# A change to a kernel

A Trainium2 kernel in raw Bass. Each change is traced through the code before it is run; then its result is given, and at the end why.

## The inputs

From the reference program:

~~~python
D_MODEL = 2048
BATCH = 1
SEQ = 256
DEPTH = 2
MIX_WIDTH = D_MODEL
HEAD_DIM = 128
ATTN_WIDTH = MIX_WIDTH // 2
N_HEADS = ATTN_WIDTH // HEAD_DIM
POOL_WIDTH = MIX_WIDTH - ATTN_WIDTH
POOL_WINDOWS = (2, 4, 8, 16)
N_POOL_GROUPS = len(POOL_WINDOWS)
POOL_GROUP = POOL_WIDTH // N_POOL_GROUPS
IN_WIDTH = 3 * ATTN_WIDTH + POOL_WIDTH
DILATED_CONFIGS = ((128, 1), (512, 4), (2048, 16))
Q_BLOCK = 64
ROPE_DIM = HEAD_DIM // 4
ROPE_THETA = 500000.0
D_FF = 4 * D_MODEL
EPS = 1e-6
NEG_BIG = -1e30
kernel_name = "hybrid_dilated_attn_multiscale_pool_encoder"
_drawn_inputs = setup_inputs
def setup_inputs(seed: int = 0) -> dict:
    key = jax.random.key(seed)
    ks = jax.random.split(key, 16)
    f32 = jnp.float32
    def gain(k, n):
        return 1.0 + 0.05 * jax.random.normal(k, (DEPTH, n), f32)
    x = jax.random.normal(ks[0], (BATCH, SEQ, D_MODEL), f32)
    positions = jnp.broadcast_to(jnp.arange(SEQ, dtype=jnp.int32), (BATCH, SEQ))
    return {
        "x": x,
        "positions": positions,
        "g_mix_pre": gain(ks[1], D_MODEL),
        "w_in": jax.random.normal(ks[2], (DEPTH, D_MODEL, IN_WIDTH), f32) * D_MODEL ** -0.5,
        "g_attn_out": gain(ks[3], ATTN_WIDTH),
        "w_pool": jax.random.normal(ks[4], (DEPTH, N_POOL_GROUPS, POOL_GROUP, POOL_GROUP), f32) * POOL_GROUP ** -0.5,
        "pool_scale": 1.0 + 0.1 * jax.random.normal(ks[5], (DEPTH, POOL_WIDTH), f32),
        "g_pool_out": gain(ks[6], POOL_WIDTH),
        "w_out": jax.random.normal(ks[7], (DEPTH, MIX_WIDTH, D_MODEL), f32) * MIX_WIDTH ** -0.5,
        "g_mix_post": gain(ks[8], D_MODEL),
        "g_ffn_pre": gain(ks[9], D_MODEL),
        "w_up": jax.random.normal(ks[10], (DEPTH, D_MODEL, D_FF), f32) * D_MODEL ** -0.5,
        "w_down": jax.random.normal(ks[11], (DEPTH, D_FF, D_MODEL), f32) * D_FF ** -0.5,
        "g_ffn_post": gain(ks[12], D_MODEL),
    }
def setup_inputs(seed=0):
    import zlib
    import numpy as np
    out = dict(_drawn_inputs(seed))
    spreads = {}
    factors = {}
    for name, (base, spread) in spreads.items():
        noise = np.random.default_rng([zlib.crc32(name.encode()), seed]).standard_normal(out[name].shape)
        drawn = base * np.exp(spread * noise) if base else spread * noise
        out[name] = __import__('jax').numpy.asarray(drawn.astype(out[name].dtype))
    for name, factor in factors.items():
        out[name] = (out[name] * factor).astype(out[name].dtype)
    return out
~~~

## The kernel

This version passes the check below. Parts that the changes do not touch are left out, as marked.

~~~python
import numpy as np
import concourse.bass as bass
from concourse import mybir
F32 = mybir.dt.float32
F32R = mybir.dt.float32r
I32 = mybir.dt.int32
ALU = mybir.AluOpType
ACT = mybir.ActivationFunctionType
AX = mybir.AxisListType
P = 128
D = 2048
SEQ = 256
DEPTH = 2
T = SEQ // P
# ... lines 15 to 18 left out
D_FF = 4 * D
ROPE = 32
# ... lines 21 to 23 left out
CH = 512
KT = D // P
PAIRS = 4
FF_GROUPS = D_FF // D
UNITS_A = 8
CHUNKS = D // CH
# ... lines 30 to 36 left out
ACC_F = ACC_B2 + CHUNKS
ACC_LAYER = ACC_F + FF_GROUPS * 2 * CHUNKS
# ... lines 39 to 50 left out
COL_X1, COL_P, COL_A, COL_POST1, COL_X2, COL_POST2 = 0, 2, 4, 6, 8, 10
# ... lines 52 to 62 left out
RING = 2 * PAIRS
# ... lines 64 to 66 left out
SLOTS = 2 * RING
PAIR_HALVES = SLOTS // PAIRS
# ... lines 69 to 77 stand in the diff
    m, e = np.frexp(v)
    return float(np.ldexp(np.trunc(np.ldexp(m, bits)), int(e) - bits))
def build(nc, x_in, positions, g_mix_pre, w_in, g_attn_out, w_pool, pool_scale, g_pool_out,
          w_out, g_mix_post, g_ffn_pre, w_up, w_down, g_ffn_post, out):
    top = [((nc.sbuf_base + 31) // 32) * 32]
    def region(nbytes):
        at = top[0]
        top[0] += (nbytes + 31) // 32 * 32
        assert top[0] <= nc.sbuf_usable_end, top[0]
        return at
    def at(name, shape, dtype, offset):
# ... lines 89 to 95 stand in the diff
    r_h = region(2 * 4 * KT * SEQ)
    h_both = at("h_both", [P, KT, 2, SEQ], F32R, r_h)
    h_hi, h_lo = h_both[:, :, 0, :], h_both[:, :, 1, :]
    qk_hi = at("qk_hi", [P, 2, 2 * SEQ], F32R, r_h)
    qk_lo = at("qk_lo", [P, 2, 2 * SEQ], F32R, r_h + 4096)
    probs = at("probs", [P, 2, T, SEQ], F32, r_h + 8192)
    probs_t = at("probs_t", [P, 2, T, SEQ], F32, r_h + 12288)
    o_sq = at("o_sq", [P, 2 * SEQ], F32, r_h + 16384)
# ... lines 104 to 117 left out
    acc = at("acc", [P, T, D], F32, r_acc)
# ... lines 119 to 131 left out
    r_post = region(4 * D)
    post_row = at("post_row", [P, D], F32, r_post)
    w_pool_s = at("w_pool_s", [P, len(WINDOWS) * 2, GROUP], F32, r_post)
# ... lines 135 to 141 stand in the diff
    t_lo = at("t_lo", [P, 3, CH], F32R, r_qkv + 24 * CH)
    r_s = ((r_qkv + 36 * CH, r_qkv + 40 * CH), (r_qkv + 44 * CH, r_xg), (r_xg + 4 * CH, r_post),
           (r_post + 4 * CH, r_post + 8 * CH))
    s_hi = [at(f"s_hi{n}", [P, 4, P], F32R, hi) for n, (hi, _) in enumerate(r_s)]
    s_sum = [at(f"s_sum{n}", [P, 4, P], F32, low) for n, (_, low) in enumerate(r_s)]
    s_lo = [at(f"s_lo{n}", [P, 4, P], F32R, low) for n, (_, low) in enumerate(r_s)]
    ident = own("ident", [P, P])
    bias = own("bias", [P, T, SEQ])
# ... lines 150 to 161 left out
    rstd = own("rstd", [P, 12])
# ... lines 163 to 176 left out
    t_bank = [nc.alloc_psum_tensor(f"t_bank{n}", [P, CH], F32) for n in range(2)]
    o_bank = nc.alloc_psum_tensor("o_bank", [P, CH], F32)
    ssa_bank = nc.alloc_psum_tensor("ssa_bank", [P, CH], F32)
    sem = nc.alloc_semaphore
# ... lines 181 to 190 left out
    hi_made, lo_made, w_used = sem("hi_made"), sem("lo_made"), sem("w_used")
    acc_done = sem("acc_done")
    acc_free = [sem(f"acc_free{t}") for t in range(T)]
    tb_done = [sem(f"tb_done{n}") for n in range(2)]
    tb_free = [sem(f"tb_free{n}") for n in range(2)]
    x_ready, xg_ready = sem("x_ready"), sem("xg_ready")
# ... lines 197 to 200 left out
    post_ready, last_ready = sem("post_ready"), sem("last_ready")
    third_done = sem("third_done")
# ... lines 203 to 209 stand in the diff
    ident_made, table_step, count_ready, bias_ready = (sem("ident_made"), sem("table_step"),
                                                      sem("count_ready"), sem("bias_ready"))
# ... lines 212 to 226 left out
    def c_cols(c):
        return slice(c * CH, (c + 1) * CH)
    def halves(row):
        return row.rearrange("p (a n) -> p a n", a=2)
    def in_turn(row):
        return row.rearrange("p (a n) -> p n a", a=2)
    def put_back(row):
        return row.rearrange("p (n a) -> p a n", a=2)
    ld = bass.ds
# ... lines 236 to 241 left out
    def result_stands(eng, t, result, hu):
        if t == 0:
            eng.wait_ge(acc_done, result + 1)
        else:
            eng.wait_ge(w_used, RING + PAIRS * hu + PAIRS)
    with nc.Block() as block:
        @block.sync
        def _(sp):
# ... lines 250 to 253 left out
            def load_half(w, l, row, col, hu, which=range(PAIRS), after=0):
                for p in which:
                    sp.wait_ge(lo_made, (hu - after) * PAIRS + p + 1)
                    src = w[ld(l, 1), ld(row + p * 2 * P, 2 * P), ld(col, CH)]
# ... lines 258 to 260 left out
            def load_side(l, row, col, p):
                src = w_down[ld(l, 1), ld(row + p * 2 * P, 2 * P), ld(col, CH)]
# ... lines 263 to 268 left out
            def load_post_row(g, l):
                src = g[ld(l, 1), :].to_broadcast([P, D])
                sp.dma_start(post_row[:, :], src).then_inc(post_row_loaded, 16)
            def load_wide(l, g, j, hu):
# ... lines 273 to 279 stand in the diff
                hu = l * HU_LAYER + HU_F + g * HU_GROUP
                with sp.Fori(0, CHUNKS) as u:
                    load_unit(w_up, l, 0, g * D + u * CH, hu + u * 2)
                load_wide(l, g, 0, hu + 2 * CHUNKS)
                if not last:
                    load_wide(l, g, 1, hu + 2 * CHUNKS + PAIR_HALVES)
                    return
                low = g * D + HALF_W
                for p in range(PAIRS):
                    load_half(w_down, l, g * D, 2 * CH, hu + 12, (p,))
                    sp.wait_ge(w_used, RING + PAIRS * (hu + 2 * CHUNKS))
# ... lines 291 to 342 left out
            for t in range(T):
                for c in range(CHUNKS):
                    sp.wait_ge(x_ready, 16 * DEPTH + t * CHUNKS + c + 1)
                    sp.dma_start(out_rows[t][:, c_cols(c)], x[:, t, c_cols(c)]).then_inc(stored, 16)
            sp.wait_ge(stored, 16 * T * CHUNKS)
        @block.tensor
        def _(pe):
            def pair(t, p, hu, half, hi, lo, k0, bank, first, last, result):
                slot = half * PAIRS + p
                begin, end = first and p == 0, last and p == PAIRS - 1
# ... lines 353 to 356 left out
                for k in range(2):
                    kt = k0 + 2 * p + k
# ... lines 359 to 368 left out
            def unit(hu, result, hi, lo, before=None, tokens_first=False):
                for n in range(4):
                    t, half = (n // 2, n % 2) if tokens_first else (n % 2, n // 2)
# ... lines 372 to 376 left out
            def turned_unit(hu, result, before=None):
                for n in range(4):
                    b, half = n % 2, n // 2
                    if half == 0:
                        pe.wait_ge(acc_free[b], result + 1)
                    for p in range(PAIRS):
                        slot = half * PAIRS + p
# ... lines 384 to 451 left out
            def first_pair(t, s):
                half, p = s // PAIRS, s % PAIRS
# ... lines 454 to 480 left out
            for l in range(DEPTH):
                hu0 = l * HU_LAYER
                a0 = l * ACC_LAYER
# ... lines 484 to 627 left out
                def turn_f(t):
                    pe.wait_ge(f_ready, l * 32 + t + 1)
                    for j in range(4):
                        tr = pe.transpose(t_bank[t][:, h_cols(j)], act_f[:, t, h_cols(j)],
                                          ident[:, :])
                    tr.then_inc(tb_done[t], 1)
                def three(bank, xh, xl, wh, wl, start, stop):
# ... lines 635 to 687 stand in the diff
                                if (t, c) == (1, 1):
                                    mm.then_inc(w_used, 1)
                                elif i == SLOTS - 1 and t == 0:
                                    mm.then_inc(acc_done, 1)
                                elif i == SLOTS - 1:
                                    mm.then_inc(third_done, 1)
                def group(g, first, last):
# ... lines 695 to 707 left out
                    with pe.Fori(2 if first else 0, CHUNKS) as u:
# ... lines 709 to 715 stand in the diff
                        unit(hu + HU_GROUP - 4, r + 2 * CHUNKS - 3, f_hi, f_lo)
                        unit(hu + HU_GROUP - 2, r + 2 * CHUNKS - 1, f_hi, f_lo, down_last, True)
                    else:
                        down_wide(g, 1, hu + 2 * CHUNKS + PAIR_HALVES, r + CHUNKS + 2)
                group(0, True, False)
                with pe.Fori(1, FF_GROUPS - 1) as g:
                    group(g, False, False)
                group(FF_GROUPS - 1, False, True)
        @block.scalar
        def _(act):
            def split_hi(hu, half, which=range(PAIRS)):
                for p in which:
                    act.wait_ge(raw_loaded[p], hu * 16 + 16)
                    act.wait_ge(w_used, hu * PAIRS + p + 1)
                    act.copy(w_hi[:, half * PAIRS + p, :], raw[:, p, :]).then_inc(hi_made, 1)
            def side_hi(n, hu, which=range(PAIRS)):
                for p in which:
                    act.wait_ge(side_loaded[p], 16 * n + 16)
                    act.sem_inc(raw_loaded[p], 16)
                    act.wait_ge(w_used, hu * PAIRS + p + 1)
                    act.copy(w_hi[:, PAIRS + p, :], raw_side[:, p, :]).then_inc(hi_made, 1)
# ... lines 737 to 742 left out
            def stationary_hi(i, dst, slot, k):
                act.wait_ge(xg_ready, i + 1)
                act.copy(dst, xg[:, slot, :].rearrange("p (k n) -> p k n", k=k)).then_inc(st_hi, 1)
# ... lines 746 to 751 left out
            def h_squares(l, h, t, which=range(CHUNKS)):
                for c in which:
                    i = t * CHUNKS + c
                    if l or h:
                        act.wait_ge(x_ready, l * 16 + 8 * h + i + 1)
# ... lines 757 to 762 left out
            def activate(l, t):
                result_stands(act, t, l * ACC_LAYER + ACC_F, l * HU_LAYER + HU_F + 1)
                act.activation(halves(act_f[:, t, :]), put_back(acc_bank[t]), ACT.Relu
                               ).then_inc(acc_free[t], 1)
                act.wait_ge(acc_free[t], 1 + l * ACC_LAYER + ACC_F + 1)
# ... lines 768 to 779 left out
            def take_proj(l, u, t):
                act.wait_ge(rstd_ready, T + l * RS_LAYER + RS_X1 + t + 1)
                result_stands(act, t, l * ACC_LAYER + u, l * HU_LAYER + u * 2 + 1)
                act.mul(halves(proj_out(u, t)), put_back(acc_bank[t]), rstd[:, COL_X1 + t:COL_X1 + t + 1]
                        ).then_inc(acc_free[t], 1)
# ... lines 785 to 822 left out
            for l in range(DEPTH):
                hu0 = l * HU_LAYER
                a0 = l * ACC_LAYER
# ... lines 826 to 911 left out
                def take_mix(t, c):
                    act.wait_ge(rstd_ready, T + l * RS_LAYER + RS_P + 1)
                    result_stands(act, t, a0 + ACC_B1 + c, hu0 + HU_B1 + c)
                    act.mul(halves(acc[:, t, c_cols(c)]), put_back(acc_bank[t]),
                            rstd[:, COL_P + t:COL_P + t + 1]).then_inc(acc_free[t], 1)
                for c in range(CHUNKS):
# ... lines 918 to 922 left out
                    act.activation(o_sq[:, :], o_bank[:, :], ACT.Square).then_inc(o_squared, 1)
# ... lines 924 to 935 left out
                def post_square(base, n, result, t, c):
                    act.wait_ge(acc_free[t], 1 + result + 1)
                    act.wait_ge(sq_done, l * SQ_LAYER + base + n)
                    act.activation(junk[:, :], acc[:, t, ld(c * CH, CH)], ACT.Square,
                                   accum_out=ss_post[:, t, ld(c, 1)]).then_inc(sq_done, 1)
# ... lines 941 to 959 left out
                def f_chunk_hi(t):
                    act.wait_ge(tb_done[t], l * TB_LAYER + TB_F + 1)
                    act.copy(f_out(f_hi, 0, t), t_bank[t][:, :].rearrange("p (k n) -> p k n", k=4)
                             ).then_inc(fhi_made, 1)
                def turned_hi(g, u, b):
                    act.wait_ge(f_ready, l * 32 + g * 8 + u * 2 + b + 1)
                    act.copy(f_part(f_hi, u, b),
# ... lines 967 to 976 stand in the diff
                    act.copy(t_hi[:, :, :], t_sum[:, :, :]).then_inc(t_hi_made, 1)
# ... lines 978 to 984 stand in the diff
                        split_hi(hu + 2, 0, (2, 3))
# ... lines 986 to 988 left out
                    if (u, 0) in SEVEN_UNIT:
                        split_hi(hu + 3, 1, (0, 1, 2))
                        s_rest(g, SEVEN_UNIT.index((u, 0)))
                        split_hi(hu + 3, 1, (3,))
                    elif u < CHUNKS - 1:
                        split_hi(hu + 3, 1)
# ... lines 995 to 1001 stand in the diff
                        h_first_unit(l, 1, hu)
                        split_hi(hu + 2, 0)
                        f_chunk_hi(0)
                        split_hi(hu + 3, 1, (0, 1, 2))
# ... lines 1006 to 1034 stand in the diff
                            post_square(SQ_F, ff_order(t, c), r + c, t, c)
                    c = 2
# ... lines 1037 to 1040 left out
                    if l < DEPTH - 1:
# ... lines 1042 to 1057 left out
        def _(dve):
            def split_lo(hu, half, which=range(PAIRS), src=raw):
                for p in which:
                    dve.wait_ge(hi_made, hu * PAIRS + p + 1)
                    slot = half * PAIRS + p
                    dve.tensor_tensor(w_lo[:, slot, :], src[:, p, :],
                                      w_hi[:, slot, :].bitcast(F32), ALU.subtract
                                      ).then_inc(lo_made, 1)
            def scaled(i, slot, bank, g, k):
                dve.wait_ge(st_lo, i + 1)
                dve.tensor_tensor(
                    xg[:, slot, :].rearrange("p (k n) -> p k n", k=k),
                    bank[:, :].rearrange("p (k n) -> p k n", k=k),
                    gain[:, g:g + k, None].to_broadcast([P, k, CH // k]), ALU.mult
                    ).then_inc(xg_ready, 1)
            def mean(col, src):
                dve.tensor_scalar(src, src, 1.0 / D, EPS, ALU.mult, ALU.add,
                                  accum_out=mean_sq[:, col:col + 1]).then_inc(mean_ready, 1)
            def add_posts(l, h, which):
                for i in which:
# ... lines 1078 to 1083 stand in the diff
                    if (t, c) == (0, CHUNKS - 1):
                        dve.wait_ge(last_ready, l * LAST_LAYER + h)
                    elif (l, i) == (DEPTH, 2 * CHUNKS - 1):
# ... lines 1087 to 1090 left out
                    dve.scalar_tensor_tensor(x[:, t, c_cols(c)], part,
                                             rstd[:, col:col + 1], x[:, t, c_cols(c)],
                                             ALU.mult, ALU.add).then_inc(x_ready, 1)
            def last_gain(l, h, t, result):
                c = CHUNKS - 1
                dve.wait_ge(post_row_loaded, l * 32 + 16 * (2 - h))
                dve.wait_ge(acc_free[t], 1 + result + 1)
                dve.tensor_tensor(xg[:, POST_SLOT[h, t, c], :], acc[:, t, c_cols(c)],
                                  post_row[:, c_cols(c)], ALU.mult).then_inc(last_ready, 1)
# ... lines 1100 to 1112 left out
            def squares(l, which):
                for c in which:
                    if l:
                        dve.wait_ge(x_ready, l * 16 + CHUNKS + c + 1)
# ... lines 1117 to 1120 left out
                    part = x[:, 1, c_cols(c)]
# ... lines 1122 to 1146 left out
            dve.memset(rstd[:, :], 1.0).then_inc(setup_done, 1)
            dve.memset(gains_d[:, :, DEPTH, :], 0.0).then_inc(setup_done, 1)
            dve.memset(gains_half[:, :, DEPTH, :], 0.0).then_inc(setup_done, 1)
# ... lines 1150 to 1206 left out
            def other_gains():
                dve.wait_ge(gains_turned, 2)
                half = KT // 2
# ... lines 1210 to 1227 left out
            for l in range(DEPTH):
                hu0 = l * HU_LAYER
                a0 = l * ACC_LAYER
# ... lines 1231 to 1258 left out
                def pool_rows(g):
# ... lines 1260 to 1266 left out
                    for n in range(g + 1):
                        near, far = ((1, 0), (1, 1), (2, 2), (4, 4))[n]
                        lo, hi = lo + near, hi - far
                        nxt = u_sum[n % 2]
# ... lines 1271 to 1273 left out
                    part = pooled_all[:, 2 * g:2 * g + 2, :]
# ... lines 1275 to 1408 left out
                def mixed(t, c):
                    result_stands(dve, t, a0 + ACC_B2 + c, hu0 + HU_B2 + c)
                    dst = halves(acc[:, t, c_cols(c)])
# ... lines 1412 to 1443 left out
                def f_chunk_lo(t):
                    dve.wait_ge(fhi_made, l * 32 + t + 1)
                    dve.tensor_tensor(f_out(f_lo, 0, t),
                                      t_bank[t][:, :].rearrange("p (k n) -> p k n", k=4),
                                      f_out(f_hi, 0, t).bitcast(F32), ALU.subtract
                                      ).then_inc(flo_made, 1)
                def turned_square(g, u, b):
# ... lines 1451 to 1453 left out
                    dve.tensor_reduce(act_f[:, b, :].rearrange("p (k a n) -> p k a n", k=2, a=2),
                                      acc_pair[b][:, :, :].rearrange("p k (s n a) -> p k a n s",
                                                                     s=2, a=2),
                                      AX.X, ALU.add).then_inc(acc_free[b], 1)
                    dve.wait_ge(acc_free[b], 1 + a0 + ACC_F + g * 8 + u + 1)
                    dve.scalar_tensor_tensor(z, z, 0.0, z, ALU.max, ALU.mult
                                             ).then_inc(f_ready, 1)
                def turned_lo(g, u, b):
                    dve.wait_ge(fhi_made, l * 32 + g * 8 + u * 2 + b + 1)
                    dve.tensor_tensor(f_part(f_lo, u, b),
                                      act_f[:, b, :].rearrange("p (k n) -> p k n", k=2),
                                      f_part(f_hi, u, b).bitcast(F32), ALU.subtract
                                      ).then_inc(flo_made, 1)
                def down_sum(g, c, t, first, bank):
                    dst = halves(acc[:, t, ld(c * CH, CH)])
                    over_mean = rstd[:, COL_X2 + t:COL_X2 + t + 1]
                    if first:
                        dve.tensor_scalar(dst, put_back(bank), over_mean, None, ALU.mult
                                          ).then_inc(acc_free[t], 1)
                    else:
                        dve.scalar_tensor_tensor(dst, put_back(bank), over_mean, dst,
                                                 ALU.mult, ALU.add).then_inc(acc_free[t], 1)
# ... lines 1476 to 1479 left out
                def wide_sums(g, j, first):
                    result = a0 + ACC_F + g * 8 + CHUNKS + 2 * j
                    hu = hu0 + HU_F + g * HU_GROUP + 2 * CHUNKS + PAIR_HALVES * j
                    for t in range(T):
                        for c in range(2):
                            if t == 0:
                                dve.wait_ge(acc_done, result + c + 1)
                            elif c == 0:
                                dve.wait_ge(third_done, wide_done(l, g, j))
                            else:
# ... lines 1490 to 1496 stand in the diff
                                      ).then_inc(s_step, 1)
                    dve.tensor_tensor(out[:, 2, :], z[:, 0, h_cols(0)], z[:, 0, h_cols(1)],
                                      ALU.subtract).then_inc(s_step, 1)
                    dve.wait_ge(s_step, no + 2)
                    dve.tensor_tensor(out[:, 1, :], out[:, 0, :], z[:, 0, h_cols(0)], ALU.subtract
                                      ).then_inc(s_step, 1)
                    dve.wait_ge(s_step, no + 3)
# ... lines 1504 to 1518 stand in the diff
                    dve.tensor_tensor(t_sum[:, 0, :], top_r, top_l, ALU.subtract
                                      ).then_inc(t_step, 1)
                    dve.wait_ge(raw_loaded[1], hu * 16 + 16)
                    dve.tensor_tensor(top_r, low_r, top_r, ALU.subtract).then_inc(t_third, 1)
                    dve.wait_ge(t_step, 3 * no + 1)
                    if again:
                        dve.wait_ge(t_used, 3 * no - 1)
                    dve.tensor_tensor(t_sum[:, 1, :], low_r, t_sum[:, 0, :], ALU.subtract
                                      ).then_inc(t_step, 1)
                    dve.wait_ge(t_step, 3 * no + 2)
                    if again:
                        dve.wait_ge(t_used, 3 * no)
                    dve.tensor_tensor(t_sum[:, 2, :], low_l, t_sum[:, 1, :], ALU.subtract
                                      ).then_inc(t_step, 1)
                    split_lo(hu, half, (0, 1))
# ... lines 1534 to 1587 stand in the diff
                            s_rest(g, 1)
                        if first and u > 1:
# ... lines 1590 to 1601 left out
                        if (u, 0) in SEVEN_UNIT:
                            s_rest(g, SEVEN_UNIT.index((u, 0)))
                        if u < CHUNKS - 1:
                            split_lo(hu + u * 2 + 3, 1, (3,))
                        turned_lo(g, u, 1)
                        if (u, 1) in SEVEN_UNIT:
# ... lines 1608 to 1614 stand in the diff
                        f_chunk_lo(0)
                        split_lo(hu + 3, 1)
                        f_chunk_lo(1)
                        for u in range(1, CHUNKS):
                            turned_unit(u)
# ... lines 1620 to 1625 stand in the diff
                    if not last:
                        wide_pair(g, 1, first)
# ... lines 1628 to 1634 stand in the diff
                    narrow_sum(g, c, 1)
                    split_lo(hu + HU_GROUP - 1, 1, (2, 3), raw_side)
                    dve.wait_ge(post_row_loaded, l * 32 + 32)
                    for c in range(CHUNKS - 1):
                        for t in range(T):
                            dve.wait_ge(sq_done, l * SQ_LAYER + SQ_F + ff_order(t, c) + 1)
                            part = acc[:, t, c_cols(c)]
# ... lines 1642 to 1671 left out
        def _(pool):
# ... lines 1673 to 1684 left out
            def post_gain(l, h, t, c):
                pool.wait_ge(sq_done, l * SQ_LAYER + (SQ_F, SQ_B2)[h]
                             + (ff_order, mix_order)[h](t, c) + 1)
                part = acc[:, t, c_cols(c)]
                pool.tensor_tensor(part, part, post_row[:, c_cols(c)], ALU.mult
                                   ).then_inc(post_ready, 1)
            def side_gain(h, t, c, result):
                pool.wait_ge(acc_free[t], 1 + result + 1)
                pool.tensor_tensor(xg[:, POST_SLOT[h, t, c], :], acc[:, t, c_cols(c)],
                                   post_row[:, c_cols(c)], ALU.mult).then_inc(post_ready, 1)
# ... lines 1695 to 1709 left out
            def rope_tables():
                ang, theta_c, r, turns, p1, p2 = (a[:, :, :] for a in rt)
                q = rt_i[:, :, :]
                half = ROPE // 2
# ... lines 1714 to 1723 left out
                for unit in (2.0 ** 20, 2.0 ** 9):
# ... lines 1725 to 1729 left out
                    part = whole - round(whole)
# ... lines 1731 to 1820 left out
def kernel(**inputs):
# ... lines 1822 to 1825 left out
    for name in _INS:
        a = np.ascontiguousarray(inputs[name])
        arrays[f"in_{name}"] = a
        args.append(nc.dram_tensor(f"in_{name}", a.shape, mybir.dt.from_np(a.dtype),
                                   kind="ExternalInput").ap())
# ... lines 1831 to 1834 left out
~~~

## The check

Each version is built for the chip and then run in the instruction-level simulator with its race detector on. The run must end, and the outputs must be finite and agree with the reference within bounds. A version can fail by a data race, a semaphore race, a deadlock, NaN or inf, wrong values, a read of memory that it has not written, or a refusal by the build. The simulator fills memory that was never written with NaN and refuses most reads of bytes that still belong to an earlier tile.

## Change 1, to the kernel above

~~~diff
--- before.py
+++ after.py
@@ -69,9 +69,12 @@
 WIDE_LAYER = 2 * FF_GROUPS - 1
 SEVEN_AT = (0, PAIRS, RING, RING + PAIRS)
 SEVEN_UNIT = ((1, 0), (1, 1), (2, 0), (2, 1))
-K_ORDER = ((4, 5, 0, 1, 6, 7, 2, 3, 8, 9, 12, 13, 10, 11, 14, 15), tuple(range(2 * RING)))
-def seven_no(l, g, n):
-    return (l * FF_GROUPS + g) * len(SEVEN_AT) + n
+K_ORDER = (4, 5, 0, 1, 6, 7, 2, 3, 8, 9, 12, 13, 10, 11, 14, 15)
+SHARED = 4
+def seven_no(l, g, j, n):
+    return ((l * WIDE_LAYER) + g * 2 + j) * len(SEVEN_AT) + n
+def shared_done(l, g, j):
+    return SHARED * (l * WIDE_LAYER + g * 2 + j)
 def wide_done(l, g, j):
     return l * WIDE_LAYER + g * 2 + j + 1
 def trunc_bits(v, bits):
@@ -89,7 +92,10 @@
         return nc.alloc_sbuf_tensor_at(name, shape, dtype, offset=offset)
     def own(name, shape, dtype=F32):
         return at(name, shape, dtype, region(4 * int(np.prod(shape[1:]))))
-    x = own("x", [P, T, D])
+    r_x = region(4 * T * D)
+    x = at("x", [P, T, D], F32, r_x)
+    kept_sums = at("kept_sums", [P, T, SHARED, CH], F32, r_x)
+    x_kept = nc.dram_tensor("x_kept", (DEPTH, T, P, D), F32, kind="Internal").ap()
     raw = own("raw", [P, RAW, 2 * CH])
     w_hi = own("w_hi", [P, RING, 2 * CH], F32R)
     w_lo = own("w_lo", [P, RING, 2 * CH], F32R)
@@ -135,7 +141,6 @@
     r_xg = region(4 * XG_SLOTS * CH)
     xg = at("xg", [P, XG_SLOTS, CH], F32, r_xg)
     rope_tmp = at("rope_tmp", [P, 4, 4, 4, ROPE // 2], F32, r_xg)
-    q_sum = at("q_sum", [P, 4, CH], F32, r_h)
     raw_side = at("raw_side", [P, RAW, 2 * CH], F32, r_h + 16384)
     t_hi = at("t_hi", [P, 3, CH], F32R, r_qkv + 12 * CH)
     t_sum = at("t_sum", [P, 3, CH], F32, r_qkv + 24 * CH)
@@ -203,7 +208,8 @@
     s_step, s_hi_made, s_lo_made = sem("s_step"), sem("s_hi_made"), sem("s_lo_made")
     t_step, t_third = sem("t_step"), sem("t_third")
     t_hi_made, t_lo_made, t_used = sem("t_hi_made"), sem("t_lo_made"), sem("t_used")
-    p_copied, q_step = sem("p_copied"), sem("q_step")
+    shared_free, q_step = sem("shared_free"), sem("q_step")
+    x_saved, x_back = sem("x_saved"), [sem(f"x_back{t}") for t in range(T)]
     f_ready, fhi_made, flo_made = sem("f_ready"), sem("fhi_made"), sem("flo_made")
     setup_done, gains_turned, gains_ready, gain_ready = (sem("setup_done"), sem("gains_turned"),
                                                          sem("gains_ready"), sem("gain_ready"))
@@ -273,7 +279,7 @@
                 for i in range(SLOTS):
                     p = i % PAIRS
                     sp.wait_ge(lo_made, (hu + i // PAIRS) * PAIRS + p + 1)
-                    src = w_down[ld(l, 1), ld(g * D + K_ORDER[j][i] * P, P), ld(j * 2 * CH, 2 * CH)]
+                    src = w_down[ld(l, 1), ld(g * D + K_ORDER[i] * P, P), ld(j * 2 * CH, 2 * CH)]
                     sp.dma_start(raw[:, p, :], src.rearrange("a p c -> p (a c)")
                                  ).then_inc(raw_loaded[p], 16)
             def load_group(l, g, last=False):
@@ -635,53 +641,58 @@
                     pe.matmul(bank, xh, in_turn(wh), start=start, stop=False)
                     pe.matmul(bank, xh, in_turn(wl), start=False, stop=False)
                     return pe.matmul(bank, xl, in_turn(wh), start=False, stop=stop)
-                def seven(g, n, hu, result):
+                def bank_free(t, c, j, result):
+                    pe.wait_ge(acc_free[t], result + (c if j else 1))
+                def seven(g, j, n, hu, result):
                     i = SEVEN_AT[n]
-                    no, s0, s1 = seven_no(l, g, n), i % RING, i % RING + 1
-                    k0, k1 = K_ORDER[0][i], K_ORDER[0][i + 1]
-                    first = n == 0
-                    p_first = first and isinstance(g, int) and g == 0
-                    p_last = isinstance(g, int) and g == FF_GROUPS - 1 and n == len(SEVEN_AT) - 1
+                    no, s0, s1 = seven_no(l, g, j, n), i % RING, i % RING + 1
+                    k0, k1 = K_ORDER[i], K_ORDER[i + 1]
+                    first, end = n == 0, n == len(SEVEN_AT) - 1
                     left, right = c_cols(0), c_cols(1)
                     early, late = h_cols(0), h_cols(1)
                     sh, sl = s_hi[n], s_lo[n]
-                    pe.wait_ge(flo_made, l * 32 + g * 8 + k1 // 2 + 1)
-                    pe.wait_ge(s_lo_made, no + 1)
+                    if j == 0:
+                        pe.wait_ge(flo_made, l * 32 + g * 8 + k1 // 2 + 1)
+                        pe.wait_ge(s_lo_made, (l * FF_GROUPS + g) * len(SEVEN_AT) + n + 1)
+                    if first and not (isinstance(g, int) and l + g + j == 0):
+                        pe.wait_ge(shared_free, shared_done(l, g, j))
                     pe.wait_ge(lo_made, (hu + i // PAIRS) * PAIRS + 2 + RAW)
                     three(ssa_bank[:, :], sh[:, 2, :], sl[:, 2, :], w_hi[:, s0, right],
-                          w_lo[:, s0, right], p_first, p_last)
+                          w_lo[:, s0, right], first, end)
                     three(t_bank[0][:, :], f_hi[:, k0, early], f_lo[:, k0, early], w_hi[:, s0, left],
-                          w_lo[:, s0, left], p_first, p_last).then_inc(w_used, 1)
+                          w_lo[:, s0, left], first, end).then_inc(w_used, 1)
                     if first:
-                        pe.wait_ge(acc_free[0], result + 1)
+                        bank_free(0, 0, j, result)
                     three(acc_pair[0][:, 0, :], f_hi[:, k1, early], f_lo[:, k1, early],
                           w_hi[:, s1, left], w_lo[:, s1, left], first, False)
+                    if first:
+                        bank_free(0, 1, j, result)
                     three(acc_pair[0][:, 1, :], sh[:, 3, :], sl[:, 3, :], w_hi[:, s1, right],
                           w_lo[:, s1, right], first, False).then_inc(w_used, 1)
                     pe.wait_ge(t_lo_made, no + 1)
                     three(t_bank[1][:, :], sh[:, 0, :], sl[:, 0, :], t_hi[:, 0, :], t_lo[:, 0, :],
-                          p_first, p_last).then_inc(t_used, 1)
+                          first, end).then_inc(t_used, 1)
                     three(o_bank[:, :], sh[:, 1, :], sl[:, 1, :], t_hi[:, 1, :], t_lo[:, 1, :],
-                          p_first, p_last).then_inc(t_used, 1)
+                          first, end).then_inc(t_used, 1)
                     if first:
-                        pe.wait_ge(acc_free[1], result + 1)
+                        bank_free(1, 0, j, result)
                     three(acc_pair[1][:, 0, :], f_hi[:, k1, late], f_lo[:, k1, late],
                           t_hi[:, 2, :], t_lo[:, 2, :], first, False).then_inc(t_used, 1)
                 def down_wide(g, j, hu, result):
                     for i in range(SLOTS):
-                        slot, kt = i % RING, K_ORDER[j][i]
-                        if j == 0 and i in SEVEN_AT:
-                            seven(g, SEVEN_AT.index(i), hu, result)
-                        if j == 0 and i - i % 2 in SEVEN_AT:
+                        slot, kt = i % RING, K_ORDER[i]
+                        if i in SEVEN_AT:
+                            seven(g, j, SEVEN_AT.index(i), hu, result)
+                        if i - i % 2 in SEVEN_AT:
                             continue
                         pe.wait_ge(lo_made, (hu + i // PAIRS) * PAIRS + i % PAIRS + 1 + RAW)
                         if j == 0:
                             pe.wait_ge(flo_made, l * 32 + g * 8 + kt // 2 + 1)
                         for t in range(T):
                             for c in range(2):
-                                if i == 0:
-                                    pe.wait_ge(acc_free[t], result + c)
-                                begin = i == 0 if j else i == 2 and (t, c) == (1, 1)
+                                begin = i == 2 and (t, c) == (1, 1)
+                                if begin:
+                                    bank_free(t, c, j, result)
                                 mm = three(acc_pair[t][:, c, :], f_hi[:, kt, h_cols(t)],
                                            f_lo[:, kt, h_cols(t)], w_hi[:, slot, c_cols(c)],
                                            w_lo[:, slot, c_cols(c)], begin, i == SLOTS - 1)
@@ -709,7 +720,7 @@
                         turned_unit(hu + u * 2, r + u)
                     def down_last(n, p):
                         if (n, p) in ((2, 3), (3, 2), (3, 3)) and l < DEPTH - 1:
-                            pe.wait_ge(q_step, 8 * (l + 1))
+                            pe.wait_ge(shared_free, SHARED * WIDE_LAYER * (l + 1))
                             h_turns(l + 1, 0, (0, 1) if n == 2 else (p,))
                     down_wide(g, 0, hu + 2 * CHUNKS, r + CHUNKS)
                     if last:
@@ -967,10 +978,10 @@
                              act_f[:, b, :].rearrange("p (k n) -> p k n", k=2)
                              ).then_inc(fhi_made, 1)
                 def s_rest(g, n):
-                    act.wait_ge(s_step, 4 * seven_no(l, g, n) + 4)
+                    act.wait_ge(s_step, 4 * ((l * FF_GROUPS + g) * len(SEVEN_AT) + n) + 4)
                     act.copy(s_hi[n][:, :, :], s_sum[n][:, :, :]).then_inc(s_hi_made, 1)
-                def seven_hi(g, n, hu, half):
-                    no = seven_no(l, g, n)
+                def seven_hi(g, j, n, hu, half):
+                    no = seven_no(l, g, j, n)
                     act.wait_ge(t_third, no + 1)
                     split_hi(hu, half, (0, 1))
                     act.wait_ge(t_step, 3 * no + 3)
@@ -978,7 +989,7 @@
                     split_hi(hu, half, (2, 3))
                 def turned_unit(g, u, hu):
                     if u == CHUNKS - 1:
-                        seven_hi(g, 0, hu + 2, 0)
+                        seven_hi(g, 0, 0, hu + 2, 0)
                     elif u == 2:
                         split_hi(hu + 2, 0, (0, 1))
                         s_rest(g, 1)
@@ -995,7 +1006,7 @@
                     turned_hi(g, u, 1)
                     if u == CHUNKS - 1:
                         s_rest(g, 3)
-                        seven_hi(g, 1, hu + 3, 1)
+                        seven_hi(g, 0, 1, hu + 3, 1)
                 def group(g, first, last):
                     hu = hu0 + HU_F + g * HU_GROUP
                     if first:
@@ -1006,29 +1017,36 @@
                         activate(l, 1)
                         split_hi(hu + 3, 1, (3,))
                         f_chunk_hi(1)
+                        act.wait_ge(x_ready, l * 16 + 16)
+                        for t in range(T):
+                            act.dma_start(x_kept[l, t], x[:, t, :]).then_inc(x_saved, 16)
                         for u in range(1, CHUNKS):
                             if u > 1:
                                 h_squares(l, 1, u - 2)
                             turned_unit(g, u, hu + u * 2)
                     else:
                         for u in range(CHUNKS):
+                            if last and u == CHUNKS - 1:
+                                act.wait_ge(q_step, 16 * l + 8)
+                                act.dma_start(x[:, 0, :], x_kept[l, 0]).then_inc(x_back[0], 16)
                             turned_unit(g, u, hu + u * 2)
-                    seven_hi(g, 2, hu + 10, 0)
-                    seven_hi(g, 3, hu + 11, 1)
+                    seven_hi(g, 0, 2, hu + 10, 0)
+                    seven_hi(g, 0, 3, hu + 11, 1)
                     if not last:
-                        for n in range(2, 2 * PAIR_HALVES):
-                            split_hi(hu + 8 + n + 2, n % 2)
+                        for n in range(PAIR_HALVES):
+                            seven_hi(g, 1, n, hu + 12 + n, n % 2)
+                        split_hi(hu + 16, 0)
+                        split_hi(hu + 17, 1)
                         return
                     split_hi(hu + 12, 0)
-                    act.wait_ge(t_used, 3 * seven_no(l, g, len(SEVEN_AT)))
+                    act.wait_ge(t_used, 3 * seven_no(l, g, 0, len(SEVEN_AT)))
                     act.dma_start(post_row[:, :], g_ffn_post[ld(l, 1), :].to_broadcast([P, D])
                                   ).then_inc(post_row_loaded, 16)
-                    for k, bank in ((0, t_bank[0]), (1, t_bank[1])):
-                        act.copy(halves(q_sum[:, k, :]), put_back(bank[:, :])).then_inc(p_copied, 1)
                     side_hi(2 * l, hu + 13)
                     split_hi(hu + HU_GROUP - 2, 0)
                     side_hi(2 * l + 1, hu + HU_GROUP - 1)
-                    act.wait_ge(q_step, 8 * (l + 1))
+                    act.wait_ge(q_step, 16 * (l + 1))
+                    act.dma_start(x[:, 1, :], x_kept[l, 1]).then_inc(x_back[1], 16)
                     r = a0 + ACC_F + g * 8 + CHUNKS
                     for c in range(2):
                         for t in range(T):
@@ -1078,6 +1096,8 @@
                     t, c = i // CHUNKS, i % CHUNKS
                     col = (COL_POST2, COL_POST1)[h] + t
                     dve.wait_ge(rstd_ready, l * RS_LAYER + h * (RS_POST1 + T) + t + 1)
+                    if not h and c == 0:
+                        dve.wait_ge(x_back[t], 16 * l)
                     part = acc[:, t, c_cols(c)]
                     if (h, t, c) in POST_SLOT:
                         part = xg[:, POST_SLOT[h, t, c], :]
@@ -1490,7 +1510,7 @@
                                 dve.wait_ge(w_used, RING + PAIRS * (hu + PAIR_HALVES))
                             down_sum(g, 2 * j + c, t, first, acc_pair[t][:, c, :])
                 def s_sums(g, n):
-                    no = 4 * seven_no(l, g, n)
+                    no = 4 * ((l * FF_GROUPS + g) * len(SEVEN_AT) + n)
                     z = act_f[:, SEVEN_UNIT[n][1], :].rearrange("p (k n) -> p k n", k=2)
                     out = s_sum[n]
                     dve.tensor_tensor(out[:, 0, :], z[:, 0, h_cols(1)], z[:, 1, h_cols(1)], ALU.add
@@ -1504,15 +1524,15 @@
                     dve.tensor_tensor(out[:, 3, :], z[:, 1, h_cols(0)], out[:, 1, :], ALU.subtract
                                       ).then_inc(s_step, 1)
                 def s_rest(g, n):
-                    dve.wait_ge(s_hi_made, seven_no(l, g, n) + 1)
+                    dve.wait_ge(s_hi_made, (l * FF_GROUPS + g) * len(SEVEN_AT) + n + 1)
                     dve.tensor_tensor(s_lo[n][:, :, :], s_sum[n][:, :, :],
                                       s_hi[n][:, :, :].bitcast(F32), ALU.subtract
                                       ).then_inc(s_lo_made, 1)
-                def seven_lo(g, n, hu, half):
-                    no = seven_no(l, g, n)
+                def seven_lo(g, j, n, hu, half, between=None):
+                    no = seven_no(l, g, j, n)
                     top_l, top_r = raw[:, 0, c_cols(0)], raw[:, 0, c_cols(1)]
                     low_l, low_r = raw[:, 1, c_cols(0)], raw[:, 1, c_cols(1)]
-                    again = not (isinstance(g, int) and l + g + n == 0)
+                    again = not (isinstance(g, int) and l + g + j + n == 0)
                     if again:
                         dve.wait_ge(t_used, 3 * no - 2)
                     dve.wait_ge(raw_loaded[0], hu * 16 + 16)
@@ -1534,54 +1554,75 @@
                     dve.wait_ge(t_hi_made, no + 1)
                     dve.tensor_tensor(t_lo[:, :, :], t_sum[:, :, :], t_hi[:, :, :].bitcast(F32),
                                       ALU.subtract).then_inc(t_lo_made, 1)
+                    if between is not None:
+                        between()
                     split_lo(hu, half, (2, 3))
-                def combine(which):
-                    q1, q5, q6, q7 = (q_sum[:, k, :] for k in range(4))
+                def shared_sums(g, j, first):
+                    if first and j == 0:
+                        dve.wait_ge(x_saved, 16 * T * (l + 1))
+                    dve.wait_ge(t_used, 3 * seven_no(l, g, j, len(SEVEN_AT)) - 1)
+                    for k, bank in enumerate((ssa_bank, t_bank[0], t_bank[1], o_bank)):
+                        dst = kept_sums[:, 1 - j, k, :]
+                        if first:
+                            dve.tensor_copy(dst, bank[:, :]).then_inc(shared_free, 1)
+                        else:
+                            dve.tensor_tensor(dst, bank[:, :], dst, ALU.add
+                                              ).then_inc(shared_free, 1)
+                def combine(j, which):
+                    q7, q1, q5, q6 = (kept_sums[:, 1 - j, k, :] for k in range(SHARED))
+                    base = 16 * l + 8 * (1 - j)
                     def into(t, c, part):
-                        dst = acc[:, t, c_cols(c)]
-                        dve.scalar_tensor_tensor(dst, part, rstd[:, COL_X2 + t:COL_X2 + t + 1], dst,
+                        dst = halves(acc[:, t, c_cols(2 * j + c)])
+                        dve.scalar_tensor_tensor(dst, put_back(part),
+                                                 rstd[:, COL_X2 + t:COL_X2 + t + 1], dst,
                                                  ALU.mult, ALU.add).then_inc(q_step, 1)
                     if which == 0:
-                        dve.wait_ge(p_copied, 2 * (l + 1))
+                        done = FF_GROUPS * 8 - (8 if j else 2)
                         for t in range(T):
-                            dve.wait_ge(acc_free[t], 1 + a0 + ACC_F + 8 * FF_GROUPS - 2)
-                        dve.tensor_tensor(halves(q6), put_back(o_bank[:, :]), halves(q1), ALU.add
-                                          ).then_inc(q_step, 1)
+                            dve.wait_ge(acc_free[t], 1 + a0 + ACC_F + done)
+                        dve.wait_ge(shared_free, shared_done(l, FF_GROUPS - 1, 1 - j))
+                        dve.tensor_tensor(q6, q6, q1, ALU.add).then_inc(q_step, 1)
                         into(0, 0, q1)
                     elif which == 1:
-                        dve.wait_ge(q_step, 8 * l + 1)
-                        dve.tensor_tensor(halves(q7), put_back(ssa_bank[:, :]), halves(q6), ALU.add
-                                          ).then_inc(q_step, 1)
+                        dve.wait_ge(q_step, base + 1)
+                        dve.tensor_tensor(q7, q7, q6, ALU.add).then_inc(q_step, 1)
                         dve.tensor_tensor(q6, q6, q5, ALU.add).then_inc(q_step, 1)
                     elif which == 2:
-                        dve.wait_ge(q_step, 8 * l + 4)
+                        dve.wait_ge(q_step, base + 4)
                         into(1, 0, q7)
                         dve.tensor_tensor(q5, q5, q7, ALU.add).then_inc(q_step, 1)
                     else:
                         into(0, 1, q6)
-                        dve.wait_ge(q_step, 8 * l + 6)
+                        dve.wait_ge(q_step, base + 6)
                         into(1, 1, q5)
-                        dve.wait_ge(q_step, 8 * l + 8)
+                        dve.wait_ge(q_step, base + 8)
                 def wide_pair(g, j, first, last=False):
                     hu = hu0 + HU_F + g * HU_GROUP + 2 * CHUNKS + PAIR_HALVES * j
-                    if j == 0:
-                        seven_lo(g, 2, hu + 2, 0)
-                        seven_lo(g, 3, hu + 3, 1)
-                        split_lo(hu + PAIR_HALVES, 0, (0, 1))
+                    seven_lo(g, j, 2, hu + 2, 0)
+                    seven_lo(g, j, 3, hu + 3, 1)
+                    nxt = hu + PAIR_HALVES
+                    if j == 0 and not last:
+                        seven_lo(g, 1, 0, nxt, 0, between=lambda: shared_sums(g, j, first))
                         wide_sums(g, j, first)
-                        split_lo(hu + PAIR_HALVES, 0, (2, 3))
-                        split_lo(hu + PAIR_HALVES + 1, 1, src=raw_side if last else raw)
+                        seven_lo(g, 1, 1, nxt + 1, 1)
+                    elif j == 0:
+                        split_lo(nxt, 0, (0, 1))
+                        shared_sums(g, j, first)
+                        split_lo(nxt, 0, (2,))
+                        wide_sums(g, j, first)
+                        split_lo(nxt, 0, (3,))
+                        split_lo(nxt + 1, 1, src=raw_side)
                     else:
-                        for n in range(PAIR_HALVES - 1):
-                            split_lo(hu + n + 2, n % 2)
-                        split_lo(hu + PAIR_HALVES + 1, 1, (0, 1))
+                        split_lo(nxt, 0)
+                        shared_sums(g, j, first)
+                        split_lo(nxt + 1, 1, (0, 1))
                         wide_sums(g, j, first)
-                        split_lo(hu + PAIR_HALVES + 1, 1, (2, 3))
+                        split_lo(nxt + 1, 1, (2, 3))
                 def group(g, first, last):
                     hu = hu0 + HU_F + g * HU_GROUP
                     def turned_unit(u):
                         if u == CHUNKS - 1:
-                            seven_lo(g, 0, hu + u * 2 + 2, 0)
+                            seven_lo(g, 0, 0, hu + u * 2 + 2, 0)
                         else:
                             split_lo(hu + u * 2 + 2, 0)
                         if u == 2:
@@ -1608,7 +1649,7 @@
                             s_sums(g, SEVEN_UNIT.index((u, 1)))
                         if u == CHUNKS - 1:
                             s_rest(g, 3)
-                            seven_lo(g, 1, hu + u * 2 + 3, 1)
+                            seven_lo(g, 0, 1, hu + u * 2 + 3, 1)
                     if first:
                         h_first_unit(l, 1, hu)
                         split_lo(hu + 2, 0)
@@ -1620,6 +1661,9 @@
                     else:
                         for u in range(CHUNKS):
                             turned_unit(u)
+                            if last and u < 2:
+                                combine(1, 2 * u)
+                                combine(1, 2 * u + 1)
                     if first:
                         dve.wait_ge(rstd_ready, T + l * RS_LAYER + RS_X2 + T)
                     wide_pair(g, 0, first, last)
@@ -1628,7 +1672,7 @@
                         return
                     c = 2
                     for p in range(PAIRS):
-                        combine(p)
+                        combine(0, p)
                         split_lo(hu + HU_GROUP - 2, 0, (p,))
                     narrow_sum(g, c, 0)
                     split_lo(hu + HU_GROUP - 1, 1, (0, 1), raw_side)
~~~

### Trace

1. The diff in order.
 - Constants: one `K_ORDER` serves both j. `seven_no(l,g,j,n)` counts 7 wide blocks a layer, and `shared_done` counts 4 drains a block.
 - Memory: `kept_sums [P,2,4,512]` lies over `x`, `x_kept` is added in DRAM, `q_sum` goes.
 - Semaphores: `p_copied` goes; `shared_free`, `x_saved`, `x_back[0..1]` come.
 - sync: `load_wide` uses the one order.
 - tensor: `seven` and `down_wide` run for j=0 and 1. The four shared banks restart per block, `bank_free` is added, and `down_last` waits on `shared_free`.
 - scalar: s counts are rewritten, `seven_hi` takes j, and DMAs save and restore `x`.
 - vector: `x_back` waits in `add_posts`; `shared_sums`, `combine(j, which)` and a reordered `wide_pair`.

2. Sizes. `x` is 2·2048·4 = 16384 B a partition and `kept_sums` 2·4·512·4 = 16384 B. Index 1-j puts j=0 over `x[:,1]` and j=1 over `x[:,0]`. Space does not grow.

3. Block numbers. FF_GROUPS = 4 and WIDE_LAYER = 7. Sevens of layer 0: g0j0 0..3, g0j1 4..7, g1j0 8..11, g3j0 24..27; layer 1 starts at 28. No gap, so every `t_*` count follows `no`. The s buffers are made once a group and keep (l*4+g)*4+n on all three engines; PE waits on `s_lo_made` only for j == 0. Pairs at i = 0, 4, 8, 12 are K (4,5), (6,7), (8,9), (10,11), and both j load in that order.

4. Can the next group overwrite `s_sum`/`s_lo` while j=1 still reads them? The new sums come from `act_f`, squared from a turned unit that PE issues after `down_wide(g,1)`. The Trainium skill's TensorE page says matmuls start and complete in program order, so that result stands after the last s read.

5. Does a restart clear a shared bank before its drain? `shared_sums` waits `3 * seven_no(l,g,j,4) - 1`. For g0j0 that is 11: sevens 0..2 give 9, then t_bank[1] makes 10 and o_bank 11; ssa and t_bank[0] were issued earlier. It adds 4 to `shared_free`. The first seven of g0j1 waits 4, g1j0 waits 8, g3j0 waits 24, and layer 1's first waits 28. All are full counts. At l=g=j=0 there is no earlier drain; the flo_made wait covers the t_bank readers `f_chunk_hi`/`f_chunk_lo`.

6. The acc pairs. For j=0 each bank waits result+1, the preceding turned result. For j=1 bank c waits result+c, so bank 0 needs result-2 (count result) and bank 1 needs result-1 (result+1). Three banks start inside seven n=0 and (1,1) at i=2, each after its `bank_free`; i=15 stops all four. Each seven raises `w_used` twice for its two slots, so ring counts hold.

7. Can DVE stall against PE in `wide_pair(g,0)`? The j=1 n=0 `seven_lo` asks `t_used` 3·4 = 12 in g0, which PE reaches within seven 3, whose `t_lo_made` is already raised. Its `split_lo` needs act copies whose `w_used` comes from half nxt-2, already split. `between` then needs 11. `wide_sums` needs PE's slot 15 of j=0, already loaded and split. Then n=1 needs `t_used` 13, from seven 4; that needs `shared_free` 4, `acc_free` and `t_lo_made` 5, all issued before. No cycle. Act runs halves hu+12..15 through `seven_hi`, then hu+16 and 17, the same order as DVE. In the last group DVE keeps order 0,1 then 2 then 3 for hu+12, matching the loads.

8. Is `x` still wanted when `kept_sums` is written? Act saves after `x_ready >= l*16+16`: the final store's 16*DEPTH+8 implies an initial 8 and 16 a layer, so 16l+16 is the state after the mixer. Two DMAs give 32; DVE waits 16*T*(l+1) = 32, then 64, the full amount. Act's `h_squares` at u = 2, 3 feed `rstd`, and DVE waits RS_X2 + T before `wide_pair(g,0)`. Transposes of x feed h, consumed long before.

9. Accumulation. g0 copies, later groups add. Does `dst` need a wait between two DVE instructions? The next add of the same slice waits for `t_used` of a seven that waited for the former `shared_free`, so the write is ordered. Each add has one PSUM input, as the PSUM page requires.

10. `combine(1, ..)` in the last group, u = 0 and 1. `acc_free` wait: 24 results past ACC_F, groups 0..2. `shared_done(l,3,0)` = 4·6 = 24 in layer 0, six drains. q_step: which 0 gives 2, which 1 gives 4, which 2 gives 6, which 3 gives 8, and waits base+1, +4, +6, +8 fall on the right writes. Destinations are chunks 2 and 3. j=0 has base 16l+8, waits 30 results and 28 drains, chunks 0 and 1. Bank order (ssa, t0, t1, o) names q7, q1, q5, q6, the old roles. The de-interleave moved from the copies and the q6 and q7 adds into `into`, where `halves(dst)` and `put_back(part)` are both [P,2,256]. The base+8 wait precedes later narrow sums.

11. Restore. Act at u = 3 of the last group waits q_step 16l+8, after the last reader of slice 0, then loads `x[:,0]`; slice 1 follows 16(l+1). The DRAM read follows the save through DVE's `x_saved` wait and q_step. Does act at u = 3 block DVE's combine at u = 1? DVE passes that with act's u = 1 work only. `add_posts` with h = 0 runs with l one past its layer (its DEPTH case shows it), so `x_back[t] >= 16*l` is exactly one completed DMA per layer; at l = 0 it is zero.

12. `down_last` replaces q_step 8(l+1) by `shared_free` 28(l+1): all four banks drained, and r_h no longer holds sums. `h_turns` is left out; next-layer x must await `x_ready`, which `add_posts` raises after `x_back`. Its body and any pool reader of x cannot be confirmed here.

13. Weighing. No count, bank start or alias shows a fault. The riskiest new access is the sum written over `x`; `dve.wait_ge(x_saved, 16 * T * (l + 1))` with the RS_X2 wait closes it going in, and `x_back` coming out. The forecast is a pass, with residual doubt over unprinted readers of `x`.

Verdict before the run: it passes the check (chance of passing: 82 in 100).

### Result

The version passed the check. It also gave the right result on a Trainium2 chip.

## Why change 1 passed

A near version deadlocked:

~~~text
DeadlockException: Deadlock detected!
simulate(): machine quiescent with 40 timeline(s) still parked — deadlock:
  core 0 I-10098: parked on SemWait { wait: SyncWait { sync_type: semaphore, id: 153, ant_name: Some("t_third"), wait_mode: sem_ge_imm, wait_value: Some(6), wait_reg: None }, receive_overhead_ns: 4 }
  core 0 I-13600: parked on SemWait { wait: SyncWait { sync_type: semaphore, id: 156, ant_name: Some("t_used"), wait_mode: sem_ge_imm, wait_value: Some(13), wait_reg: None }, receive_overhead_ns: 11 }
[cut]
~~~

From that version to this one:

~~~diff
--- before.py
+++ after.py
@@ -1529,5 +1529,5 @@
                                       s_hi[n][:, :, :].bitcast(F32), ALU.subtract
                                       ).then_inc(s_lo_made, 1)
-                def seven_lo(g, j, n, hu, half, after_sums=None, between=None):
+                def seven_lo(g, j, n, hu, half, between=None):
                     no = seven_no(l, g, j, n)
                     top_l, top_r = raw[:, 0, c_cols(0)], raw[:, 0, c_cols(1)]
@@ -1551,6 +1551,4 @@
                     dve.tensor_tensor(t_sum[:, 2, :], low_l, t_sum[:, 1, :], ALU.subtract
                                       ).then_inc(t_step, 1)
-                    if after_sums is not None:
-                        after_sums()
                     split_lo(hu, half, (0, 1))
                     dve.wait_ge(t_hi_made, no + 1)
@@ -1606,5 +1604,6 @@
                     if j == 0 and not last:
                         seven_lo(g, 1, 0, nxt, 0, between=lambda: shared_sums(g, j, first))
-                        seven_lo(g, 1, 1, nxt + 1, 1, after_sums=lambda: wide_sums(g, j, first))
+                        wide_sums(g, j, first)
+                        seven_lo(g, 1, 1, nxt + 1, 1)
                     elif j == 0:
                         split_lo(nxt, 0, (0, 1))
~~~

The version passes. One place where it can break is `wide_pair`, for j = 0 in a group that is not last. Rule from the code: DVE must run `wide_sums` before any wait that PE can meet only after it.

The first j=1 block begins with no = 4. There `seven` runs `bank_free(0, 0, j, result)` before the matmuls that raise `t_used`. That `acc_free[0]` count comes from `down_sum` inside `wide_sums(g, 0, first)`. The next `seven_lo(g, 1, 1, nxt + 1, 1)` has no = 5 and opens with `dve.wait_ge(t_used, 3 * no - 2)`, which is 13. Sevens 0 to 3 give only 12, so the 13th increment must come from seven 4.

The passing order puts `wide_sums(g, j, first)` on its own line ahead of that call. The near version passed it as `after_sums`, run only after the third `t_sum` write and so behind the wait for 13.

The message fits: I-13600 is parked on `t_used` 13. I-10098 waits for `t_third` 6, which is `act.wait_ge(t_third, no + 1)` for no = 5, raised by DVE after its own wait. PE's parked `acc_free` wait is likely; the message does not print it. The near version on a chip: not run.

The trace in hindsight. Step 7 decided it: it traced `t_used` 13 to seven 4 and noted that this needs `acc_free`, with `wide_sums` issued before the wait. The near version's message shows exactly that wait unmet. Recounted and right: waits 11, 12 and 13, `shared_free` 4, 24 and 28, `x_saved` 32 and 64, and q_step 2, 4, 6 and 8. 

Step 11 inferred the `l` passed to `add_posts`, whose call sites are left out. Step 12 left open the body of `h_turns` and other readers of `x`. The simulator pass settles those doubts for the check, and the separate chip run gave the right result.

To carry over. When a drain of accumulator banks is moved among interleaved per-block waits, check that it is issued ahead of every wait that the matmul engine can satisfy only after those banks are free. Look at the waits at the head of the helper that would carry it.
